# A change to a kernel

A Trainium2 kernel in raw Bass. Each change is traced through the code before it is run; then its result is given, and at the end why.

## The inputs

From the reference program:

~~~python
D_MODEL = 1024
BATCH = 1
SEQ = 512
DEPTH = 2
HEAD_DIM = 64
SWA_HEADS = 6
SWA_KV_HEADS = 2
SWA_GROUP = SWA_HEADS // SWA_KV_HEADS
WINDOW = 128
POOL_WINDOWS = (2, 4, 8, 16)
POOL_GROUP_DIM = 64
POOL_DIM = POOL_GROUP_DIM * len(POOL_WINDOWS)
MLA_HEADS = 6
Q_LORA = 256
KV_LORA = 128
QK_NOPE = 64
QK_ROPE = 32
V_HEAD = 64
QK_HEAD = QK_NOPE + QK_ROPE
ROPE_THETA = 10000.0
Q_BLOCK = 128
N_BUCKETS = 32
MAX_DISTANCE = 128
SWA_Q_DIM = SWA_HEADS * HEAD_DIM
SWA_KV_DIM = SWA_KV_HEADS * HEAD_DIM
MLA_OUT_DIM = MLA_HEADS * V_HEAD
IN_SPLITS = (SWA_Q_DIM, SWA_KV_DIM, SWA_KV_DIM, POOL_DIM, Q_LORA, KV_LORA, QK_ROPE)
IN_DIM = sum(IN_SPLITS)
MIX_DIM = SWA_Q_DIM + POOL_DIM + MLA_OUT_DIM
D_FF = -(-8 * D_MODEL // (3 * 256)) * 256
EPS = 1e-6
CHUNK = 64
MEM_LEN = 256
N_MIXERS = 2
N_A = (DEPTH + 1) // 2
N_B = DEPTH // 2
D_LRU = D_MODEL // 2
LRU_BLOCKS = 8
LRU_BLK = D_LRU // LRU_BLOCKS
CONV_WIDTH = 4
LRU_C = 8.0
FOX_HEADS = 8
FOX_HD = 64
XA_HEADS = 4
XA_HD = 128
def setup_inputs(seed=0):
    out = dict(first_inputs(seed))
    for name, value in second_inputs(seed + 1).items():
        if name != "x":
            out[name + "_2"] = value
    return out
def setup_inputs(seed=0):
    import zlib
    import numpy as np
    out = dict(_drawn_inputs(seed))
    spreads = {}
    factors = {'attn_norm': 3.745,
     'swa_q_gain': 8.0,
     'swa_k_gain': 8.0,
     'swa_sinks': 64.0,
     'pool_scale': 4.257,
     'mla_q_a_gain': 8.0,
     'mla_kv_a_gain': 8.0,
     'mla_q_nope_gain': 8.0,
     'mla_q_rope_gain': 8.0,
     'mla_k_nope_gain': 8.0,
     'mla_k_rope_gain': 8.0,
     'ffn_norm': 2.681,
     'norm_mix_2': 2.982,
     'norm_mem_2': 8.0,
     'xa_q_gain_2': 8.0,
     'xa_k_gain_2': 8.0,
     'b_rgate_2': 26.231,
     'b_igate_2': 27.16,
     'fox_q_gain_2': 22.379,
     'fox_k_gain_2': 24.426,
     'norm_mlp_2': 3.879,
     'conv_b_2': 3.029}
    for name, (base, spread) in spreads.items():
        noise = np.random.default_rng([zlib.crc32(name.encode()), seed]).standard_normal(out[name].shape)
        drawn = base * np.exp(spread * noise) if base else spread * noise
        out[name] = __import__('jax').numpy.asarray(drawn.astype(out[name].dtype))
    for name, factor in factors.items():
        out[name] = (out[name] * factor).astype(out[name].dtype)
    return out
~~~

## The kernel

This version passes the check below. Parts that the changes do not touch are left out, as marked.

~~~python
from contextlib import ExitStack
import numpy as np
import concourse.bass as bass
from concourse import mybir
F32 = mybir.dt.float32
F32R = mybir.dt.float32r
I32 = mybir.dt.int32
ALU = mybir.AluOpType
ACT = mybir.ActivationFunctionType
AX_X = mybir.AxisListType.X
P = 128
D = 1024
T = 512
KT = D // P
TB = T // P
M_MEM = 256
# ... lines 17 to 36 left out
def _columns():
# ... lines 38 to 44 left out
    for l in range(2):
# ... lines 46 to 57 left out
        take(f"mem{l}", 8)
# ... lines 59 to 85 left out
    def up(self, k=1):
        self.n += k
        return self.at()
# ... lines 89 to 91 left out
    def up(self):
        return self.count.at(self.u + 1)
# ... lines 94 to 110 left out
    before = [c.n for c in kept]
# ... lines 112 to 129 left out
class Mixer:
    def __init__(self, kind, name, heads, per_unit, rows, scale, tile0, group, kidx):
        self.kind, self.name, self.heads, self.per_unit = kind, name, heads, per_unit
        self.rows, self.scale, self.tile0, self.group, self.kidx = rows, scale, tile0, group, kidx
# ... lines 134 to 155 left out
    def tile(self, h):
        return self.tile0 + (h if self.name == "xa" else h // 2)
# ... lines 158 to 170 left out
SWA = Mixer("band", "swa", 6, 2, 64, 1.0, 0, 0, None)
# ... lines 172 to 174 left out
def build(nc, a):
    with ExitStack() as ctx:
# ... lines 177 to 186 left out
        x = view("x", X_AT, [KT, T])
        h = view("h", H_AT, [KT, 2, T], F32R)
# ... lines 189 to 223 left out
        def col(name, k=0):
            c = COLS[name] + k
            return vec[:, c:c + 1]
# ... lines 227 to 254 left out
        M_AT, O_AT = A_AT, A_AT + 32768
# ... lines 256 to 272 left out
        up = view("up", O_AT + 40960, [2, T])
# ... lines 274 to 276 left out
        memx = view("memx", M_AT, [KT, M_MEM])
        memh = view("memh", M_AT + 16384, [KT, 2, M_MEM], F32R)
# ... lines 279 to 327 left out
        h_hi_ready = sem("h_hi_ready")
# ... lines 329 to 350 left out
        def segments():
            for l, kind in enumerate(layers):
                j = l % 2
                if kind == "A":
# ... lines 355 to 357 left out
                    yield a["w_down_a"][j], 2 * KT, DOWN_A
                else:
                    yield (a["w_in_r"], N_IN_R, BLOCKS) if kind == "R" else (a["w_in_f"], N_IN_F, BLOCKS)
                    yield a["w_out_b"][j], N_OUT, BLOCKS
                    for half in range(2):
                        yield a["w_up"][j, half], HALF_B // 2, BLOCKS
                        yield a["w_down_b"][j, half], KT, BLOCKS
        block = ctx.enter_context(nc.Block())
        @block.sync
        def _(sp):
# ... lines 368 to 399 left out
            def side_loads(l, kind):
# ... lines 401 to 404 left out
                else:
                    sp.dma_start(memx[:, :, :], a["mem"].rearrange("(k p) t -> p k t", p=P)).then_inc(ld_mem, 16)
# ... lines 407 to 419 left out
            for l, kind in enumerate(layers):
# ... lines 421 to 431 left out
                if kind == "A":
                    bias_loads()
                    bk.close(USES_IN_A)
                    bk.close(SWA.uses())
# ... lines 436 to 464 left out
            for d in range(KT):
                sp.wait_ge(free[d % 2], bk.emptied(d % 2, d // 2))
                sp.dma_start(a["out"][d * P:(d + 1) * P, :], x[:, d, :]).then_inc(st_out, 16)
            sp.wait_ge(st_out, 16 * KT)
        @block.gpsimd
        def _(pool):
# ... lines 471 to 526 left out
            def tsc(out, in0, scale=1.0):
                pool.tensor_scalar(out, in0, scale, 1.0, ALU.mult, ALU.mult).then_inc(hi_done, 1)
                pool.wait_ge(hi_done, hi.up())
            def windows(l):
                pool.wait_ge(up_ready, l + 1)
                pool.wait_ge(ld_invc, 16 * (l + 1))
                def doubled(dst, src, rows, w):
                    tt(dst[rows, w:T], src[rows, w:T], src[rows, 0:T - w], ALU.add)
                    tsc(dst[rows, 0:w], src[rows, 0:w])
                every, high, low = slice(0, P), slice(64, P), slice(0, 64)
                for j in range(2):
# ... lines 538 to 548 left out
                    tsc(dpool[:, j, 0, :], t0)
                    tt(dpool[:, j, 1, :], t0, dpool[:, j, 0, :].bitcast(F32), ALU.subtract)
                    pool.sem_inc(pool_ready, 1)
            def mixed(rows, k, src=None):
# ... lines 553 to 555 left out
                tsc(act[rows, k, 0, :], src)
# ... lines 557 to 559 left out
            def prep(m, u):
                pool.wait_ge(hi_ready, qkh.up())
                s, sk = m.slot(u), m.kslot(u)
                q, n = m.qrows(), m.nkeys()
                tt(ql[s][q, :], t[q, 0, :], qh[s][q, :].bitcast(F32), ALU.subtract)
                for r, (k_hi, k_lo) in key_parts(m, u):
                    tt(k_lo[r, 0:n], t[r, 1, 0:n], k_hi[r, 0:n].bitcast(F32), ALU.subtract)
                pool.sem_inc(qk_ready, 1)
            def attention(m, nxt=None, chunk_at=None, recurrence=False, second_at=None, slot_done=None):
                prep(m, 1)
                for hd in range(m.heads + 2):
                    if m.starts(hd):
                        prep(m, m.starts(hd))
# ... lines 573 to 581 left out
                    if hd == m.heads and nxt:
                        prep(nxt, 0)
# ... lines 584 to 587 left out
            for l, kind in enumerate(layers):
# ... lines 589 to 591 left out
                if kind == "A":
                    bk.close(USES_IN_A)
                    prep(SWA, 0)
                    windows(l)
                    attention(SWA, MLA, 3)
                    attention(MLA, second_at=3, slot_done=7)
                elif kind == "R":
                    bk.close(USES_IN_R)
                    prep(XA, 0)
                    attention(XA, None, 2, True, second_at=4, slot_done=3)
                else:
                    bk.close(USES_IN_F)
                    prep(FOX, 0)
# ... lines 605 to 623 left out
        def _(pe):
# ... lines 625 to 649 left out
            def chunk():
                nonlocal g, fresh
                pe.wait_ge(w_ready, wr.up())
                g += 1
                fresh = True
                return (g - 1) % 2
            def tile(b, s, blk, n, v, wait=None, start=True, stop=True, off=0):
                for k in range(n):
                    if wait is not None:
                        pe.wait_ge(wait.sem, wait.up())
                    hi, lo = v(k + off, 0), v(k + off, 1)
                    last = passes(ps[b][:, 0:hi.shape[-1]], wh[s][:, blk + k, :], wl[s][:, blk + k, :],
                                  hi, lo, start and k == 0, stop and k == n - 1)
                return last
            def lead_pair(b0, b1, s):
                for j, b in enumerate((b0, b1)):
                    for k in range(KT - 1):
# ... lines 667 to 671 left out
                k = KT - 1
# ... lines 673 to 676 left out
            def token_major(b, s, src, tb, width, col=0):
# ... lines 678 to 680 left out
                for k in range(KT):
                    w_hi = wh[s][:, k * per:(k + 1) * per, :].rearrange("p b n -> p (b n)")
                    w_lo = wl[s][:, k * per:(k + 1) * per, :].rearrange("p b n -> p (b n)")
                    last = passes(ps[b][:, col:col + width], src[:, k, 0, cols], src[:, k, 1, cols],
                                  w_hi, w_lo, k == 0, k == KT - 1)
                return last
            def h_rows(k, half):
# ... lines 688 to 702 left out
            def done(last, tt):
                last.then_inc(ready[tt % 4], 1)
            def claim(tt):
                pe.wait_ge(free[tt % 4], bk.emptied(tt % 4, tt // 4 - 1))
                return tt % 4
            pe.wait_ge(consts_ready, 1)
            pe.wait_ge(ld_relb, 16)
            pe.wait_ge(ld_hot, 16)
            for half in range(2):
                pe.matmul(ps[4 + half][0:SWA_HEADS, 0:384], relb[0:32, 0:SWA_HEADS],
                          cst[0:32, C_HOT + 384 * half:C_HOT + 384 * (half + 1)],
                          start=True, stop=True).then_inc(ready[4 + half], 1)
            bk.close({4: 1, 5: 1})
            def in_a():
                lead_pair(claim(0), claim(1), chunk())
                norm_sums(True)
                for c in range(1, 4):
                    s = chunk()
                    for j in range(2):
                        tt = 2 * c + j
                        done(tile(claim(tt), s, 8 * j, KT, h_rows), tt)
                        if tt == 4:
                            pe.wait_ge(free[7], bk.emptied(7))
                            pe.wait_ge(sq_ready, sqr.up())
                            pe.matmul(ps[7][:, :], ones[:, :], sq[:, 0, :], start=True, stop=False).then_inc(sq_used, 1)
                            pe.wait_ge(sq_ready, sqr.up())
                            pe.matmul(ps[7][:, :], ones[:, :], sq[:, 1, :], start=False, stop=True).then_inc(ready[7], 1)
                            pe.wait_ge(free[6], bk.emptied(6))
                            pe.wait_ge(sq_ready, sqr.up())
                            pe.matmul(ps[6][:, :], ones[:, :], sq[:, 0, :], start=True, stop=True).then_inc(ready[6], 1)
                            pe.wait_ge(free[5], bk.emptied(5, -1))
                            gathered(3, 9, slice(64, 96), 5, 3, True, False)
                s = chunk()
                b0 = claim(8)
                for b in range(TB):
# ... lines 738 to 748 stand in the diff
                for b in range(TB):
                    cols = slice(b * P, (b + 1) * P)
                    bb = claim(11 + b)
                    done(passes(ps[bb][:, 0:384], ckvn[:, 0, cols], ckvn[:, 1, cols], w_hi, w_lo, True, True), 11 + b)
                for i in range(3):
                    bb = claim(15 + i)
                    done(passes(ps[bb][:, :], wh[s][:, 8 + i, :], wl[s][:, 8 + i, :], ckvn[:, 0, :], ckvn[:, 1, :],
# ... lines 756 to 765 stand in the diff
                    else:
                        gathered(1, i - 1, slice(0, 96), 5, 10 + i, False, False)
                gathered(1, 5, slice(0, 96), 5, 16, False, True)
                bk.close(late(USES_IN_A))
                return s
            def pooled(s, i):
                pe.wait_ge(pool_ready, poolr.up())
                pe.wait_ge(free[7], bk.emptied(7, i))
                passes(ps[7][:, :], wh[s][:, 12 + i, :], wl[s][:, 12 + i, :], dpool[:, i, 0, :],
                       dpool[:, i, 1, :], True, True).then_inc(ready[7], 1)
            def mem_in(t0, n0, gu, then=None):
                pe.wait_ge(mem_ready, mr.up(KT))
                pe.wait_ge(free[7], bk.emptied(7))
                pe.matmul(ps[7][:, 0:M_MEM], ones[:, :], ssq[:, 0:M_MEM], start=True, stop=True).then_inc(ready[7], 1)
                pe.wait_ge(free[6], bk.emptied(6))
                for b in range(2):
                    last = pe.matmul(ps[6][:, b:b + 1], ssq[:, b * P:(b + 1) * P], ones[:, 0:1],
                                     start=True, stop=True)
                last.then_inc(ready[6], 1)
                for c in range(2):
                    if c and then:
                        then()
                    s = chunk()
                    for j in range(2):
                        tt = t0 + 2 * c + j
                        done(tile(claim(tt), s, 8 * j, KT, lambda k, half: memh[:, k, half, :]), tt)
                pe.wait_ge(free[5], bk.emptied(5, gu - 1))
            def mem_values(t0):
                for c in range(2):
                    s = chunk()
                    for mb in range(2):
                        tt = t0 + 2 * c + mb
                        done(token_major(claim(tt), s, memh, mb, 256), tt)
# ... lines 799 to 801 left out
            def in_r():
                lead_pair(claim(0), claim(1), chunk())
                norm_sums(True)
                for c in range(1, 6):
                    s = chunk()
                    for j in range(2):
                        tt = 2 * c + j
                        done(tile(claim(tt), s, 8 * j, KT, h_rows), tt)
# ... lines 810 to 814 left out
                s = chunk()
                for j in range(4):
                    pe.wait_ge(uc_ready, ucr.up())
                    for gate in range(2):
                        tt = 16 + 2 * j + gate
                        bb = claim(tt)
                        done(passes(ps[bb][:, :], wh[s][:, 4 * gate + j, :], wl[s][:, 4 * gate + j, :],
# ... lines 822 to 826 left out
            def in_f():
                lead_pair(claim(0), claim(1), chunk())
                norm_sums(True)
                for tt in range(2, 9):
                    if tt % 2 == 0:
                        s = chunk()
                    done(tile(claim(tt), s, 8 * (tt % 2), KT, h_rows), tt)
# ... lines 834 to 839 left out
                for c in range(2):
                    s = chunk()
                    for b in range(TB):
                        tt = 9 + 4 * c + b
                        done(token_major(claim(tt), s, h, b, 256), tt)
# ... lines 845 to 847 left out
                for c in range(2):
                    s = chunk()
                    for j in range(2):
                        tt = 17 + 2 * c + j
                        done(tile(claim(tt), s, 8 * j, KT, h_rows), tt)
# ... lines 853 to 865 left out
            def prep(m, u):
                spread_to(6, u, u, m.group)
                if m.name == "swa":
                    if u == 0:
                        spread_to(7, 0, 3, m.group)
                elif m.name == "mla":
                    spread_to(7, 1 + u, 6 + u // 2, m.group)
                elif m.name == "fox":
                    spread_to(7, u, 4 + u, m.group)
                else:
                    spread_to(7, u, u, 64, M_MEM)
            def start(m):
                pe.wait_ge(rs_ready, rsr.up(2 if m.name == "xa" else 1))
                if m.name == "mla":
                    spread_to(7, 0, 9, m.group)
                prep(m, 0)
            def attention(m, vcols, keys, heads=None, nxt=None, s_pool=None):
# ... lines 883 to 981 left out
                prep(m, 1)
                score_rows(0, 0)
                score_rows(0, 1)
                for hd in range(m.heads + 1):
                    if hd + 1 < m.heads:
                        score_rows(hd + 1, 0)
                    if m.starts(hd):
                        prep(m, m.starts(hd))
# ... lines 990 to 1003 left out
            def out_proj(waits):
                def block(s, j, k):
                    return passes(ps[j][:, :], wh[s][:, 8 * j + k, :], wl[s][:, 8 * j + k, :],
                                  act[:, k, 0, :], act[:, k, 1, :], k == 0, k == KT - 1)
                for c in range(N_OUT):
                    s = chunk()
                    for j in range(2):
                        pe.wait_ge(free[j], bk.emptied(j, -1))
                        for k in range(KT - 1 if c == 0 else KT):
# ... lines 1013 to 1017 left out
                    if c == 0:
                        pe.wait_ge(mixed_ready, mixr.up(waits[KT - 1]))
                        for j in range(2):
                            block(s, j, KT - 1).then_inc(ready[j], 1)
# ... lines 1022 to 1024 left out
            def up_body(first):
                def body(i):
                    for s2 in range(2):
                        s = chunk()
# ... lines 1029 to 1034 left out
                        for j in range(2):
                            b = 2 * s2 + j
                            pe.wait_ge(free[b], bk.emptied(b, -1))
                            tile(b, s, 8 * j, KT, h_rows).then_inc(ready[b], 1)
                    bk.close({0: 1, 1: 1, 2: 1, 3: 1})
                return body
            def down_body(chunks, blocks):
                def body(i):
                    for b in range(2):
                        pe.wait_ge(free[b], bk.emptied(b, -1))
                        for c in range(chunks):
                            s = chunk()
# ... lines 1047 to 1051 left out
            for l, kind in enumerate(layers):
                if kind == "A":
                    s_pool = in_a()
                    bias_loaded[0] += 48
                    attention(SWA, lambda hd, j: vos[:, j, 64 * (hd % 2):64 * (hd % 2) + P], TB,
# ... lines 1057 to 1060 left out
                    repeat(pe, kept, KT // 2, down_body(2, DOWN_A), (ar,))
                else:
# ... lines 1063 to 1072 left out
                    for half in range(2):
                        repeat(pe, kept, HALF_B // 4, up_body(half == 0), (hr,))
                        repeat(pe, kept, KT // 2, down_body(1, HALF_B), (ar,))
                bk.close({7: 1})
        @block.scalar
        def _(sc):
# ... lines 1079 to 1090 left out
            def fn(out, in_, f, **kw):
                return sc.activation(out, in_, f, **kw)
            def exp_set():
                sc.preload_act_table_set("natural_log_exp_and_others")
            def stat(b, u, rows, n, scale):
# ... lines 1096 to 1099 left out
                fn(nt[rows, 0, 0:n], ps[b][rows, 0:n], ACT.Ln, scale=scale, bias=col("eps")[rows]).then_inc(act_step, 1)
                sc.wait_ge(act_step, step.up())
                fn(nt[rows, 1, 0:n], nt[rows, 0, 0:n], ACT.Exp, scale=-0.5).then_inc(stat_y, 1)
            def prep(m, u, after=None):
                sc.wait_ge(norm_qk, nqk.up())
                if after is not None:
                    sc.wait_ge(ready[3], bk.filled(3, (2 * after + 1) if m.kind == "causal" else after))
                q, n = m.qrows(), m.nkeys()
                last = fn(qh[m.slot(u)][q, :], t[q, 0, :], ACT.Copy)
                for r, (k_hi, k_lo) in key_parts(m, u):
                    last = fn(k_hi[r, 0:n], t[r, 1, 0:n], ACT.Copy)
                last.then_inc(hi_ready, 1)
            def square_rows(k, b, gains):
                sc.wait_ge(free[b], bk.emptied(b))
                sc.wait_ge(h_ready, hr.at(-1))
                fn(h[:, k, 0, :], x[:, k, :], ACT.Copy, scale=col(gains, k)).then_inc(h_hi_ready, 1)
                fn(sq[:, b, :], x[:, k, :], ACT.Square).then_inc(square_ready, 1)
# ... lines 1117 to 1119 left out
            for dst, c0 in ((ident, C_IDENT), (ones, C_ONES), (ident_r, C_IDENT), (anti_r, C_ANTI), (neg_ones_r, C_ONES),
                            (maskt_r, C_MASKT), (maskq_r, C_MASKQ)):
                fn(dst[:, :], cst[:, c0:c0 + P], ACT.Copy, scale=-1.0 if dst is neg_ones_r else 1.0)
            fn(gather[:, :, :].rearrange("p a n -> p (a n)"), cst[:, C_GATHER:C_GATHER + 256], ACT.Copy)
            last = fn(spread[:, :, :].rearrange("p a n -> p (a n)"), cst[:, C_SPREAD:C_SPREAD + N_SPREAD * P], ACT.Copy)
            last.then_inc(consts_ready, 1)
            sc.wait_ge(ld_x, 16)
            for k in range(KT):
                if k >= 2:
                    sc.wait_ge(h_ready, hr.at(-1))
                fn(h[:, k, 0, :], x[:, k, :], ACT.Copy, scale=col("attn0", k)).then_inc(h_hi_ready, 1)
                fn(sq[:, k % 2, :], x[:, k, :], ACT.Square).then_inc(square_ready, 1)
                hr.n += 1
            sc.wait_ge(turns_ready, 1)
            fn(rev[:, :], ang[:, :], ACT.Sin).then_inc(sines_ready, 1)
            exp_set()
            bk.close({4: 1, 5: 1})
            def squares(order):
# ... lines 1138 to 1149 left out
                    mk = marks[n - 2]
                    if isinstance(mk, int):
                        sc.wait_ge(sq_used, base + mk)
                    else:
                        sc.wait_ge(ready[mk[0]], bk.filled(*mk))
                def square(n, rows, src, width=T):
                    wait_for(n)
                    fn(sq[rows, n % 2, 0:width], src, ACT.Square).then_inc(sq_ready, 1)
                return square
            full = slice(0, P)
            def in_a():
                square = squares(["u", (7, 1), (6, 1), "u", "u", "u", "u", (4, 0)] + ["u"] * 8 + [(5, 0)])
                stat(7, 0, full, T, 1.0 / D)
                stat(6, 0, full, TB, 1.0 / D)
                for n, (src, b, u) in enumerate([(cq[:, 0, :], 0, 0), (cq[:, 1, :], 1, 0), (ckv[:, :], 2, 0)]):
                    sc.wait_ge(free[b], bk.emptied(b, u))
                    square(n, full, src)
                sc.wait_ge(free[3], bk.emptied(3))
                square(3, slice(64, 96), krr[64:96, :])
                stat(7, 1, full, T, 1.0 / 256)
                stat(6, 1, full, T, 1.0 / 128)
                for i in range(4):
                    sc.wait_ge(free[i], bk.emptied(i, 1))
                    square(4 + i, full, swq[:, i, :] if i < 3 else swk[:, :])
                stat(4, 0, slice(0, 32), T, 1.0)
                for b in range(TB):
                    tt = 11 + b
                    sc.wait_ge(ready[tt % 4], bk.filled(tt % 4, tt // 4))
                    fn(vom[:, b, :].rearrange("p (h a c) -> p h a c", h=3, a=3)[:, :, 0::2, :],
                       ps[tt % 4][:, 0:384].rearrange("p (h a c) -> p h a c", h=3, a=2),
                       ACT.Copy).then_inc(free[tt % 4], 1)
                for i in range(3):
                    tt = 15 + i
# ... lines 1183 to 1208 stand in the diff
                    square(i, full, rxq[:, i, :])
                stat(7, 1, full, M_MEM, 1.0 / D)
                stat(6, 1, full, 2, 1.0 / D)
                stat(4, 0, slice(0, 32), T, 1.0)
                for i in range(4):
                    sc.wait_ge(free[i], bk.emptied(i, 3))
                    square(4 + i, full, rxk[:, i, :], M_MEM)
                stat(5, 0, slice(0, 32), M_MEM, 1.0)
                for i in range(4):
                    fn(rg[:, i, :], rg[:, i, :], ACT.Gelu_apprx_tanh).then_inc(gelu_ready, 1)
                for j in range(4):
                    for gate, bias, dst in ((1, "ib", ru), (0, "rb", ra)):
                        tt = 16 + 2 * j + gate
                        sc.wait_ge(ready[tt % 4], bk.filled(tt % 4, tt // 4))
                        fn(dst[:, j, :], ps[tt % 4][:, :], ACT.Sigmoid, bias=col(bias, j)).then_inc(free[tt % 4], 1)
                sc.wait_ge(free[2], bk.emptied(2, 5))
                for j in range(4):
                    fn(rth[:, j, :], ra[:, j, :], ACT.Tanh, scale=csp[:, j:j + 1]).then_inc(act_step, 1)
                    step.up()
                sc.wait_ge(act_step, step.at())
                for j in range(4):
                    fn(ra[:, j, :], ra[:, j, :], ACT.Exp, scale=csn[:, j:j + 1]).then_inc(act_step, 1)
                    step.up()
                sc.wait_ge(act_step, step.at())
                prep(XA, 0)
                for j in range(4):
                    fn(rth[:, j, :], rth[:, j, :], ACT.Sqrt).then_inc(sqrt_ready, 1)
                exp_set()
                bk.close(USES_IN_R)
            def in_f():
                square = squares(["u"] * 7 + [(4, 0)] + ["u"] * 3 + [(4, 1)] + ["u"] * 3 + [(5, 1)])
                stat(7, 0, full, T, 1.0 / D)
                stat(6, 0, full, TB, 1.0 / D)
                sc.wait_ge(fz_ready, 1)
                fn(fa[0:16, :], fz[0:16, :], ACT.Abs).then_inc(act_step, 1)
                sc.wait_ge(act_step, step.up())
# ... lines 1245 to 1251 stand in the diff
                    sc.wait_ge(free[tt % 4], bk.emptied(tt % 4, tt // 4))
                    square(i, full, fq[:, i, :] if i < 4 else fk[:, i - 4, :])
                stat(4, 0, slice(0, 32), T, 1.0)
                for i in range(4):
                    tt = 17 + i
                    sc.wait_ge(free[tt % 4], bk.emptied(tt % 4, tt // 4))
                    square(8 + i, full, fxq[:, i, :])
                stat(4, 1, slice(0, 32), T, 1.0)
                stat(7, 1, full, M_MEM, 1.0 / D)
                stat(6, 1, full, 2, 1.0 / D)
                prep(FOX, 0)
                for i in range(4):
                    tt = 21 + i
                    sc.wait_ge(free[tt % 4], bk.emptied(tt % 4, tt // 4))
                    square(12 + i, full, fxk[:, i, :], M_MEM)
                stat(5, 1, slice(0, 32), M_MEM, 1.0)
                bk.close(USES_IN_F)
            def attention(m, l, nxt=None):
                def exponentials(hd):
                    pt = pts[m.name][hd % 2]
                    if m.kind == "causal":
                        for j in range(TB):
                            b, n = 2 + j % 2, T - j * P
                            sc.wait_ge(ready[b], bk.filled(b, 2 * hd + j // 2))
                            bias = nck[:, j, 2 * hd:2 * hd + 1] if m.name == "fox" else 0.0
                            ins = fn(pt[:, j * T:j * T + n], ps[b][:, 0:n], ACT.Exp, scale=m.scale, bias=bias)
                            ins.then_inc(free[b], 1)
                    else:
                        for j in range(2):
                            n = 384 if m.kind == "band" and j == 1 else T
                            sc.wait_ge(ready[2 + j], bk.filled(2 + j, hd))
                            ins = fn(pt[:, j * T:j * T + n], ps[2 + j][:, 0:n], ACT.Exp, scale=m.scale)
                            ins.then_inc(free[2 + j], 1)
                    if m.name == "swa":
# ... lines 1286 to 1288 left out
                        fn(es[s, :], ps[5][s, :], ACT.Exp, bias=col(f"sink{l}", sink)[s]).then_inc(free[5], 1)
                def reciprocal(hd):
# ... lines 1291 to 1298 left out
                    fn(rt[v, :], src, ACT.Ln).then_inc(act_step, 1)
                    sc.wait_ge(act_step, step.up())
                    fn(rt[v, :], rt[v, :], ACT.Exp, scale=-1.0).then_inc(recip_ready, 1)
                def diagonals(hd, half):
# ... lines 1303 to 1309 left out
                    for i in (0, 1) if half == 0 else (2, 3):
                        ins = fn(dgs[m.name][hd % 2][:, i, :], ident[:, :], ACT.Copy, scale=mx[hd % 2][:, i:i + 1])
# ... lines 1312 to 1314 left out
                prep(m, 1)
                diagonals(0, 1)
                for hd in range(m.heads + 2):
# ... lines 1318 to 1323 left out
                    if m.starts(hd):
                        prep(m, m.starts(hd), hd)
                    if hd == m.heads and nxt:
                        prep(nxt, 0)
# ... lines 1328 to 1330 left out
            def rounded(k, src):
                sc.wait_ge(prod_ready, prod.up())
                dst = act[:, k, 0, :] if isinstance(k, int) else act[:, bass.ds(k, 1), 0, :].rearrange("p a t -> p (a t)")
                fn(dst, src, ACT.Copy).then_inc(act_hi_ready, 1)
            def silu_body(i):
                for s in range(2):
                    sc.wait_ge(free[2 * s], bk.emptied(2 * s))
                    fn(t[:, 2 + s, :], t[:, s, :], ACT.Silu).then_inc(silu_ready, 1)
# ... lines 1339 to 1344 left out
            def row_squares(gains):
                for k in range(KT):
# ... lines 1347 to 1349 left out
            for l, kind in enumerate(layers):
                if kind == "A":
                    in_a()
                    attention(SWA, l, MLA)
                    attention(MLA, l)
                    if l == 0:
                        sc.wait_ge(lam_in, 1)
                        fn(sm[:, 20:24], sm[:, 16:20], ACT.Exp, scale=-1.0).then_inc(lam_out, 1)
# ... lines 1358 to 1382 left out
        def _(dve):
# ... lines 1384 to 1396 left out
            hhi = Count(h_hi_ready, kept)
# ... lines 1398 to 1411 left out
            def tsc(out, in0, s1, s2=None, op0=ALU.mult, op1=ALU.bypass, sig=chain):
                dve.tensor_scalar(out, in0, s1, s2, op0, op1).then_inc(sig.sem, 1)
                dve.wait_ge(sig.sem, sig.up())
# ... lines 1415 to 1417 left out
            def split(src, hi, lo, sig):
                tsc(hi, src, 1.0)
                tt(lo, src, hi.bitcast(F32), ALU.subtract, sig)
            def stat(b, u, rows, n, scale, out, last=sdone):
# ... lines 1422 to 1424 left out
                tsc(v, ps[b][rows, 0:n], scale, EPS, ALU.mult, ALU.add, bk.empties(b, u))
# ... lines 1426 to 1428 left out
            def head_stat(b, u, n, group):
                stat(b, u, slice(0, 32), n, 1.0, t[0:32, 3, 0:n])
                rows = slice(group, group + 32)
                tsc(rsh[rows, 0:n], t[0:32, 3, 0:n], 1.0)
                tsc(t[rows, 2, 0:n], t[0:32, 3, 0:n], 1.0)
                tt(rsl[rows, 0:n], t[rows, 2, 0:n], rsh[rows, 0:n].bitcast(F32), ALU.subtract, rsr)
# ... lines 1435 to 1440 left out
            def normed_rows(k, gains):
                dve.wait_ge(square_ready, sqd.up())
                tt(ssq[:, :], ssq[:, :], sq[:, k % 2, :], ALU.add)
                dve.wait_ge(h_hi_ready, hhi.up())
                stt(h[:, k, 1, :], x[:, k, :], col(gains, k), h[:, k, 0, :].bitcast(F32), ALU.mult, ALU.subtract, hr)
# ... lines 1446 to 1451 left out
            for k in range(KT):
                normed_rows(k, "attn0")
            dve.wait_ge(ld_pos, 16)
            tsc(t[:, 0, :], posi[:, :], 1.0)
            tsc(t[:, 1, :], t[:, 0, :], col("freq"))
            tsc(t[:, 2, :], t[:, 1, :], float(1 / (2 * np.pi)), col("turn"), ALU.mult, ALU.add)
            tsc(t[:, 2, :], t[:, 2, :], 12582912.0, None, ALU.add)
            tsc(t[:, 2, :], t[:, 2, :], 12582912.0, None, ALU.subtract)
# ... lines 1460 to 1464 left out
            tsc(t[:, 1, :], t[:, 1, :], col("phase"), None, ALU.add)
# ... lines 1466 to 1468 left out
            tsc(cs[:, :], rev[:, :], col("sign"))
            for name in ("swaq0", "swaq1", "foxq"):
                tsc(col(name), col(name), HEAD_SCALE)
# ... lines 1472 to 1479 left out
            tsc(exh[six, :], ext[six, :], 1.0)
# ... lines 1481 to 1483 left out
            def decay_rates():
                lam = vec[:, COLS["lam"]:COLS["lam"] + 4]
                tsc(sm[:, 24:28], lam, -1.0)
                dve.tensor_tensor(sm[:, 16:20], sm[:, 24:28], lam, ALU.max).then_inc(lam_in, 1)
                dve.wait_ge(lam_out, 1)
                tsc(sm[:, 28:32], sm[:, 20:24], 2.0, None, ALU.add)
# ... lines 1490 to 1493 left out
                tsc(csp, sm[:, 28:32], 1.0 / 19, 1.0 / 17, ALU.mult, ALU.add)
                for odd in (15, 13, 11, 9, 7, 5, 3, 1):
                    tt(csp, csp, sm[:, 28:32], ALU.mult)
                    tsc(csp, csp, 1.0 / odd, None, ALU.add)
                tt(csp, csp, sm[:, 20:24], ALU.mult)
                tsc(sm[:, 24:28], sm[:, 24:28], 0.0, 4.0, ALU.max, ALU.mult)
                stt(csp, csp, 8.0, sm[:, 24:28], ALU.mult, ALU.add)
                tsc(csn, csp, -2.0)
            def evac(b, u, dst, rows=full, width=T):
                dve.wait_ge(ready[b], bk.filled(b, u))
                tt(dst, ps[b][rows, 0:width], rstd[rows, 0:width], ALU.mult, bk.empties(b, u))
            def in_a(l):
                tsc(cgk[:, :], cs[:, :], col(f"mlakr{l}"))
                stat(7, 0, full, T, 1.0 / D, rstd[:, :])
                stat(6, 0, full, TB, 1.0 / D, rtok)
                evac(0, 0, cq[:, 0, :])
                evac(1, 0, cq[:, 1, :])
                evac(2, 0, ckv[:, :])
                evac(3, 0, krr[64:P, :], slice(64, P))
                tt(krp[64:96, :], krr[64:96, :], cgk[64:96, :], ALU.mult)
                tt(t[64:96, 0, :], krr[96:P, :], cgk[96:P, :], ALU.mult)
                tt(krp[64:96, :], krp[64:96, :], t[64:96, 0, :], ALU.add)
                dve.wait_ge(sq_ready, sqr.n + 4)
                tsc(cgq[:, :], cs[:, :], col(f"mlaq{l}"))
                dve.memset(vom[:, :, :].rearrange("p b n -> p (b n)"), 1.0).then_inc(dve_step, 1)
                dve.wait_ge(dve_step, chain.up())
                dve.memset(vos[:, :, :].rearrange("p b n -> p (b n)"), 1.0).then_inc(dve_step, 1)
                dve.wait_ge(dve_step, chain.up())
                evac(0, 1, swq[:, 0, :])
                stat(7, 1, full, T, 1.0 / 256, t[:, 1, :])
                for k in range(2):
                    stt(t[:, 0, :], cq[:, k, :], col(f"cq{l}", k), t[:, 1, :], ALU.mult, ALU.mult)
                    split(t[:, 0, :], cqn[:, k, 0, :], cqn[:, k, 1, :], chain if k == 0 else lat)
                stat(6, 1, full, T, 1.0 / 128, t[:, 1, :])
                stt(t[:, 0, :], ckv[:, :], col(f"ckv{l}"), t[:, 1, :], ALU.mult, ALU.mult)
                split(t[:, 0, :], ckvn[:, 0, :], ckvn[:, 1, :], lat)
                evac(1, 1, swq[:, 1, :])
                evac(2, 1, swq[:, 2, :])
                evac(3, 1, swk[:, :])
                dve.wait_ge(ready[0], bk.filled(0, 2))
                for b in range(TB):
                    tsc(vos[:, b, :].rearrange("p (a c) -> p a c", a=3)[:, 0::2, :],
# ... lines 1536 to 1544 stand in the diff
                if l == 0:
                    dve.wait_ge(st_ext, 32)
                for i in range(MLA_HEADS):
                    b, u = (18 + i) % 4, (18 + i) // 4
                    dve.wait_ge(ready[b], bk.filled(b, u))
                    dve.wait_ge(sq_ready, s0 + 12 + i)
                    tt(qc[0:96, i, :], ps[b][0:96, :], cgq[0:96, :], ALU.mult)
                    tt(ts[64:96, :], ps[b][96:P, :], cgq[96:P, :], ALU.mult, bk.empties(b, u))
                    tt(qc[64:96, i, :], qc[64:96, i, :], ts[64:96, :], ALU.add)
                sqr.n += 17
                bk.close(late(USES_IN_A))
            def mixed_out():
                if mixo.n >= 2:
                    dve.wait_ge(mixed_ready, mixs.at(-1))
                mixs.n += 1
                return sq[:, mixo.n % 2, :]
            def pooled(l, j):
                dve.wait_ge(ready[7], bk.filled(7, 1 + j))
                tsc(up[:, j, :], ps[7][:, :], col(f"pools{l}", j), sig=bk.empties(7, 1 + j))
            def mem_row(j, k):
# ... lines 1565 to 1571 stand in the diff
                stat(7, 1, full, M_MEM, 1.0 / D, scale[:, 0:M_MEM])
                stat(6, 1, full, 2, 1.0 / D, rtokm)
            def mem_keys(t0, xk, scale):
                for i in range(4):
                    b, u = (t0 + i) % 4, (t0 + i) // 4
                    dve.wait_ge(ready[b], bk.filled(b, u))
                    tt(xk[:, i, :], ps[b][:, 0:M_MEM], scale[:, 0:M_MEM], ALU.mult, bk.empties(b, u))
            def mem_values(t0, xv, i):
                b, u = (t0 + i) % 4, (t0 + i) // 4
                dve.wait_ge(ready[b], bk.filled(b, u))
                c, mb = i // 2, i % 2
                tsc(xv[:, mb, c * 256:(c + 1) * 256], ps[b][:, 0:256], rtokm[:, mb:mb + 1], sig=bk.empties(b, u))
            def in_r(j):
                stat(7, 0, full, T, 1.0 / D, rstd[:, :])
                stat(6, 0, full, TB, 1.0 / D, rtok)
                dve.memset(ssq[:, 0:M_MEM], 0.0).then_inc(dve_step, 1)
                dve.wait_ge(dve_step, chain.up())
                for i in range(12):
                    dst = (ru, rg, rxq)[i // 4]
# ... lines 1591 to 1598 stand in the diff
                head_stat(5, 0, M_MEM, 64)
                bk.close(EARLY_IN)
                start(XA, 2)
                for i in range(4):
                    mem_values(24, rxv, i)
                bk.close(late(USES_IN_R))
            def recurrence(i):
                dve.wait_ge(sqrt_ready, sqrtr.up())
                w, hs = nt[:, 0, :], nt[:, 1, :]
                stt(w, ra[:, i, :], 1.0, rth[:, i, :], ALU.add, ALU.mult)
                tt(w, w, ru[:, i, :], ALU.mult)
                tt(w, w, uc[:, i, :], ALU.mult)
                dve.tensor_tensor_scan(hs, ra[:, i, :], w, 0.0, ALU.mult, ALU.add).then_inc(dve_step, 1)
                dve.wait_ge(dve_step, chain.up())
                dve.wait_ge(gelu_ready, gel.up())
                dst = mixed_out()
                tt(dst, hs, rg[:, i, :], ALU.mult, mixo)
            def conv(i):
                tsc(uc[:, i, :], ru[:, i, :], col("convw", 12 + i), col("convb", i), ALU.mult, ALU.add)
                for back in (1, 2, 3):
                    w = col("convw", 4 * (3 - back) + i)
                    stt(uc[:, i, back:T], ru[:, i, 0:T - back], w, uc[:, i, back:T], ALU.mult, ALU.add)
                split(uc[:, i, :], uch[:, i, 0, :], uch[:, i, 1, :], ucr)
            def in_f(j):
                dve.memset(vof[:, :, :].rearrange("p b n -> p (b n)"), 1.0).then_inc(dve_step, 1)
                dve.wait_ge(dve_step, chain.up())
                stat(7, 0, full, T, 1.0 / D, rstd[:, :])
                stat(6, 0, full, TB, 1.0 / D, rtok)
                r = slice(0, 16)
                evac(0, 0, fz[r, :], r)
                dve.tensor_scalar(fz[r, :], fz[r, :], col("bf")[r], None, ALU.add).then_inc(fz_ready, 1)
                dve.wait_ge(fz_ready, 1)
                dve.wait_ge(fl_ready, 1)
# ... lines 1632 to 1637 left out
                tsc(fch[r, :], fa[r, :], -1.0)
# ... lines 1639 to 1646 left out
                tsc(nck[:, :, :].rearrange("p b n -> p (b n)"), ps[5][:, 0:64], 1.0, sig=bk.empties(5, 0))
                for c in range(2):
                    for b in range(TB):
# ... lines 1650 to 1653 left out
                        tsc(dst, src, rtok[:, b:b + 1], sig=bk.empties(n % 4, n // 4))
                head_stat(4, 0, T, 0)
# ... lines 1656 to 1658 left out
                tsc(rsh[32:64, :], t[0:32, 3, :], 1.0)
                tsc(t[32:64, 2, :], t[0:32, 3, :], 1.0)
# ... lines 1661 to 1667 left out
                head_stat(5, 1, M_MEM, 64)
                bk.close(late(USES_IN_F))
            tq, tk = t[:, 0, :], t[:, 1, :]
            def prep(m, l, u):
                dve.wait_ge(ready[6], bk.filled(6, u))
                if nqk.n:
                    dve.wait_ge(qk_ready, nqk.at())
                rows = slice(0, 96) if m.name == "mla" else full
                if m.name == "mla":
                    tt(tq[rows, :], qc[rows, u, :], ps[6][rows, :], ALU.mult, bk.empties(6, u))
                else:
                    src, g = {"swa": (swq, f"swaq{l}"), "fox": (fq, "foxq"),
                              "xa": (rxq if layers[l] == "R" else fxq, f"xaq{l - 2}")}[m.name]
                    stt(tq, src[:, u, :], col(g), ps[6][:, :], ALU.mult, ALU.mult, bk.empties(6, u))
                if m.name == "swa":
                    if u == 0:
                        dve.wait_ge(ready[7], bk.filled(7))
                        stt(tk, swk[:, :], col(f"swak{l}"), ps[7][:, :], ALU.mult, ALU.mult, bk.empties(7, 0))
                elif m.name == "mla":
                    dve.wait_ge(ready[7], bk.filled(7, 1 + u))
                    r = slice(64 * (u % 2), 64 * (u % 2) + 64)
                    stt(tk[0:64, :], kraw[r, u // 2, :], col(f"mlak{l}")[r], ps[7][r, :], ALU.mult, ALU.mult,
                        bk.empties(7, 1 + u))
                elif m.name == "fox":
                    dve.wait_ge(ready[7], bk.filled(7, u))
                    if u == 1:
                        halves(key_tiles["fox"][1])
                    stt(tk, fk[:, u, :], col("foxk"), ps[7][:, :], ALU.mult, ALU.mult, bk.empties(7, u))
                else:
                    dve.wait_ge(ready[7], bk.filled(7, u))
                    xk, n = rxk if layers[l] == "R" else fxk, M_MEM
                    stt(tk[:, 0:n], xk[:, u, :], col(f"xak{l - 2}"), ps[7][:, 0:n], ALU.mult, ALU.mult,
                        bk.empties(7, u))
                dve.sem_inc(norm_qk, 1)
                nqk.up()
# ... lines 1703 to 1710 left out
            def start(m, l):
                if m.name in ("swa", "fox"):
                    halves(key_tiles[m.name][0])
                if m.name == "mla":
                    dve.wait_ge(ready[7], bk.filled(7, 0))
                    for s in range(2):
                        zero(kh[s], slice(96, P))
                        zero(kl[s], slice(96, P))
                    r = slice(64, 96)
                    tt(ts[r, :], krp[r, :], ps[7][r, :], ALU.mult, bk.empties(7, 0))
                    for s in range(2):
                        split(ts[r, :], kh[s][r, :], kl[s][r, :], chain)
                prep(m, l, 0)
            def attention(m, l, nxt=None):
                def maxima(hd, half):
# ... lines 1726 to 1741 left out
                    if m.name == "swa":
                        dve.wait_ge(free[b], bk.emptied(b, hd))
                        two_mx = mxs[:, 2 * half:2 * half + 2]
                        dve.tensor_scalar(two_mx, two_mx, col(f"sink{l}", 3 * (hd % 2) + hd // 2), None,
# ... lines 1746 to 1760 left out
                prep(m, l, 1)
                maxima(0, 1)
                if m.name == "swa":
                    head_stat(5, -1, T, 32)
                for hd in range(m.heads + 2):
                    if hd + 1 < m.heads:
                        maxima(hd + 1, 0)
                    if m.starts(hd):
                        prep(m, l, m.starts(hd))
# ... lines 1770 to 1784 left out
            def resid(gains):
# ... lines 1786 to 1788 left out
                for k in range(KT):
# ... lines 1790 to 1818 left out
            for l, kind in enumerate(layers):
                if kind == "A":
                    in_a(l)
                    attention(SWA, l, MLA)
# ... lines 1823 to 1898 left out
def vectors(v):
# ... lines 1900 to 1912 left out
    for l in range(2):
# ... lines 1914 to 1926 left out
        put(f"mem{l}", v["norm_mem_2"][l])
# ... lines 1928 to 1955 left out
def kernel(**inputs):
# ... lines 1957 to 1965 left out
    gate, up = v["w_gate"], v["w_up"]
# ... lines 1967 to 1970 left out
    arrays = {
# ... lines 1972 to 1978 left out
        "mem": v["mem_2"][0].T,
# ... lines 1980 to 2005 left out
~~~

## The check

Each version is built for the chip and then run in the instruction-level simulator with its race detector on. The run must end, and the outputs must be finite and agree with the reference within bounds. A version can fail by a data race, a semaphore race, a deadlock, NaN or inf, wrong values, a read of memory that it has not written, or a refusal by the build. The simulator fills memory that was never written with NaN and refuses most reads of bytes that still belong to an earlier tile.

## Change 1, to the kernel above

~~~diff
--- before.py
+++ after.py
@@ -738,11 +738,11 @@
                     last = token_major(b0, s, h, b, P, col=b * P)
                 done(last, 8)
                 done(tile(claim(9), s, 8, KT, h_rows), 9)
+                s = chunk()
+                done(tile(claim(10), s, 0, KT, h_rows), 10)
                 pe.wait_ge(free[4], bk.emptied(4, -1))
                 for i in range(4):
                     gathered(0, i, slice(0, P), 4, 4 + i, i == 0, i == 3)
-                s = chunk()
-                done(tile(claim(10), s, 0, KT, h_rows), 10)
                 pe.wait_ge(lat_ready, lat.up(2))
                 w_hi = wh[s][:, 11:14, :].rearrange("p b n -> p (b n)")
                 w_lo = wl[s][:, 11:14, :].rearrange("p b n -> p (b n)")
@@ -756,10 +756,11 @@
                                 True, True), 15 + i)
                     if i:
                         gathered(0, 5 + i, slice(0, P), 5, 7 + i, False, False)
+                s = chunk()
                 bk.close(EARLY_IN)
-                start(SWA)
-                s = chunk()
                 for i in range(MLA_HEADS):
+                    if i == 2:
+                        start(SWA)
                     done(tile(claim(18 + i), s, 2 * i, 2, lambda k, half: cqn[:, k, half, :]), 18 + i)
                     if i == 0:
                         gathered(0, 8, slice(0, P), 5, 10, False, False)
@@ -1183,26 +1184,28 @@
                     sc.wait_ge(ready[tt % 4], bk.filled(tt % 4, tt // 4))
                     square(8 + i, full, ps[tt % 4][:, :])
                     fn(kraw[:, i, :], ps[tt % 4][:, :], ACT.Copy).then_inc(free[tt % 4], 1)
-                prep(SWA, 0)
                 for i in range(MLA_HEADS):
+                    if i == 2:
+                        prep(SWA, 0)
                     tt = 18 + i
                     sc.wait_ge(ready[tt % 4], bk.filled(tt % 4, tt // 4))
                     square(11 + i, slice(0, 96), ps[tt % 4][0:96, :])
                 stat(5, 0, slice(0, 32), T, 1.0)
                 bk.close(USES_IN_A)
-            def mem_squares():
+            def mem_squares(j):
                 sc.wait_ge(ld_mem, 16 * mem_loads[0])
                 for k in range(KT):
                     if k >= 2:
                         sc.wait_ge(mem_ready, mr.at(-1))
                     fn(sq[:, k % 2, 0:M_MEM], memx[:, k, :], ACT.Square).then_inc(square_ready, 1)
+                    fn(memh[:, k, 0, :], memx[:, k, :], ACT.Copy, scale=col(f"mem{j}", k)).then_inc(h_hi_ready, 1)
                     mr.n += 1
             mem_loads = [0]
             def in_r():
                 square = squares(["u", "u", "u", (4, 0), "u", "u", "u", (5, 0)])
                 stat(7, 0, full, T, 1.0 / D)
                 stat(6, 0, full, TB, 1.0 / D)
-                mem_squares()
+                mem_squares(0)
                 sc.wait_ge(mem_ready, mr.at())
                 for i in range(4):
                     sc.wait_ge(free[i], bk.emptied(i, 2))
@@ -1245,7 +1248,7 @@
                 fn(fe[0:16, :], fa[0:16, :], ACT.Exp, scale=-1.0).then_inc(act_step, 1)
                 sc.wait_ge(act_step, step.up())
                 fn(fa[0:16, :], fe[0:16, :], ACT.Ln, bias=col("one")[0:16]).then_inc(fl_ready, 1)
-                mem_squares()
+                mem_squares(1)
                 sc.wait_ge(mem_ready, mr.at())
                 for i in range(8):
                     tt = 1 + i
@@ -1536,9 +1539,9 @@
                         ps[0][:, b * P:(b + 1) * P].rearrange("p (a c) -> p a c", a=2), rtok[:, b:b + 1],
                         sig=chain if b < TB - 1 else bk.empties(0, 2))
                 evac(1, 2, up[:, 0, :])
-                head_stat(4, 0, T, 0)
                 evac(2, 2, up[:, 1, :])
                 dve.sem_inc(up_ready, 1)
+                head_stat(4, 0, T, 0)
                 bk.close(EARLY_IN)
                 start(SWA, l)
                 s0 = sqr.n
@@ -1565,7 +1568,7 @@
                 c = f"mem{j}"
                 dve.wait_ge(square_ready, sqd.up())
                 tt(ssq[:, 0:M_MEM], ssq[:, 0:M_MEM], sq[:, k % 2, 0:M_MEM], ALU.add)
-                tsc(memh[:, k, 0, :], memx[:, k, :], col(c, k))
+                dve.wait_ge(h_hi_ready, hhi.up())
                 stt(memh[:, k, 1, :], memx[:, k, :], col(c, k), memh[:, k, 0, :].bitcast(F32),
                     ALU.mult, ALU.subtract, mr)
             def mem_out(scale):
@@ -1591,8 +1594,8 @@
                     evac(i % 4, i // 4, dst[:, i % 4, :])
                     if i < KT:
                         mem_row(j, i)
-                    if 4 <= i < 8:
-                        conv(i - 4)
+                    if i >= 5 and i % 2:
+                        conv((i - 5) // 2)
                 mem_out(t[:, 1, :])
                 head_stat(4, 0, T, 32)
                 mem_keys(12, rxk, t[:, 1, :])
~~~

### Trace

1. The diff, in order.
 - PE `in_a`: `chunk()` and tile 10 (bank 2) now run before the four `gathered` calls into bank 4.
 - PE `in_a`: the last `chunk()` precedes `bk.close(EARLY_IN)`. `start(SWA)` (banks 6 and 7, `rs_ready`) runs at i == 2, after tiles 18 and 19.
 - ScalarE `in_a`: `prep(SWA, 0)` moves to i == 2, after `square(11)` and `square(12)`.
 - ScalarE `mem_squares(j)`: now also writes `memh[:, k, 0, :]` and increments `h_hi_ready`. Callers pass 0 and 1.
 - VectorE `in_a`: `head_stat(4, 0, T, 0)` moves behind `evac(2, 2, ...)` and the increment of `up_ready`.
 - VectorE `mem_row`: the `tsc` into `memh` hi becomes a wait on `h_hi_ready`.
 - VectorE `in_r`: `conv(0..3)` moves from i = 4..7 to i = 5, 7, 9, 11.

2. Can tile 10 stall before the gathers? `claim(10)` waits for `bk.emptied(2, 1)`, which is VectorE `evac(2, 1, swq[:, 2, :])`. VectorE reaches it after `stat(7, 1)` and `stat(6, 1)`, which rest on squares 0 to 2. PE consumed those at `tt == 4`. No gather of squares 4..7 lies on that path.

3. ScalarE at that point: `square(4)` and `square(5)` wait on marks 2 and 3, `(6, 1)` and "u", both served at `tt == 4`. `square(6)` waits for the use of square 4, now after tile 10. Tile 10 needs only VectorE and a chunk, so ScalarE waits longer but does not stop. The sequence of gathers is still 4, 5, 6, 7, so the `sq_used` numbers hold.

4. The moved `head_stat(4)`: `evac(2, 2)` needs tile 10, now ahead of the bank 4 gathers, so the new VectorE order matches PE's. `lat_ready` is signalled before both. `claim(14)` wants `bk.emptied(2, 2)`, now given without waiting for bank 4. GpSimd is told `up_ready` sooner, but runs `prep(SWA, 0)` before `windows(l)`, and that needs `hi_ready`, later than `head_stat`. The `up` rows were written by evacuations that waited for completion.

5. Does the earlier last `chunk()` make a cycle through weight preparation? The producer of `w_ready` is left out. If GpSimd took part, its last input chunk would have to precede `attention(SWA, ...)`, because `prep(m, 1)` there needs ScalarE's attention, after tile 18. The printed branch starts with `prep(SWA, 0)` and `windows(l)`; no printed line there ahead of `attention(SWA, ...)` prepares a chunk. The slot for chunk 7 was last used by chunk 5, and tile 10 of chunk 6 follows all those reads. No cycle is visible.

6. The MLA loop on PE.
 - i = 0: `claim(18)` is bank 2, needing tile 14, freed by ScalarE's `vom` copy. Then square 10 is gathered.
 - i = 1: `claim(19)` is bank 3, needing tile 15, freed by the `kraw` copy. Then `gathered(1, 0, ..., 5, 11)` needs `square(11)`.
 - i = 2: `start(SWA)`, then tile 20 in bank 0, which needs tile 16, also freed by ScalarE.
 - i = 4: `claim(22)` needs tile 18 emptied by VectorE.

7. ScalarE beside it: `square(11)` waits for tile 18 and square 9's use. `square(12)` waits for tile 19 and square 10's use. Only then does `prep(SWA, 0)` wait on `norm_qk`. PE needs square 11 to reach `start`, and that lies before the prep. VectorE sits in `start(SWA, l)` until banks 6 and 7 are filled at i == 2, then sends `norm_qk`. ScalarE continues to `square(13)`, which PE wants at i = 3. VectorE empties tile 18 after `start`, two trips before `claim(22)` needs it. The suspected deadlock does not form; i == 2 is early enough.

8. Bank 5 holds an open group across `start(SWA)`. The Trainium skill's PSUM page says a first matmul clears written bits only for its own bank and quadrants. `start` writes banks 6 and 7, so bank 5's sum survives. `bk.close(EARLY_IN)` still precedes `start` and `claim(18)`, so their counts keep the same base.

9. Is there a new race with `t`? VectorE's i = 0 trip waits only for `square(11)`, now before ScalarE's prep reads `t[q, 0, :]`. The trip writes `qc` and `ts`, whose addresses are left out. In the version before, GpSimd's `prep` read `t` rows 0 and 1 and `qh` with nothing ordering it against that trip. An alias of `ts` or `qc` with those bytes would already have raced in a kernel that passed under the detector. The next `t[:, 0, :]` write is in VectorE `prep`, behind `qk_ready`.

10. `nt` is rewritten by ScalarE `stat(5, 0)` after the loop. ScalarE has passed the `norm_qk` wait by then, so VectorE has finished `head_stat(4)`. `rsh` and `rsl` for the first group are complete at `rs_ready`; the later head stat in SWA attention uses rows from 32.

11. `memh` hi: ScalarE issues Square with `square_ready`, then Copy with `h_hi_ready`, eight times. VectorE waits on each once per row through `hhi.up()`, then its `stt` reads hi and increments `mem_ready`. PE reads `memh` after `mr.up(KT)`, so both halves are ordered. Eight increments meet eight counted waits, leaving the norm rows in step, unless a left-out line counts `h_hi_ready` elsewhere. The k >= 2 wait on `mem_ready` still covers `sq`.

12. Operands: the destination is F32R in SBUF, the source fp32, the scale a [128, 1] column, the same form as `square_rows`. `take(f"mem{l}", 8)` gives both names 8 columns. `f"xaq{l - 2}"` puts R at layer 2 and F at layer 3, so `l % 2` gives 0 and 1, matching VectorE's `f"mem{j}"`.

13. Is ScalarE's earlier write of `memh` safe against old bytes? It spans 8*2*256*4 = 16384 bytes from `M_AT + 16384`. ScalarE first passes `stat(7, 0, ...)`, which waits for this layer's PE norm sums, after the previous layer's down projection. The TensorE page says matmuls complete in program order, so earlier PE reads are over. In `in_f`, VectorE's forget-gate work after `fl_ready` can now run beside this write. The addresses of `fz`, `fa` and `fch` are left out, so no overlap can be shown.

14. `conv`: (5-5)//2 = 0 and (11-5)//2 = 3, so all four run. `ru[:, 0..3]` was evacuated at i = 0..3. PE takes the gate tiles per `uc_ready`, and ScalarE overwrites `ru[:, j, :]` only from those tiles, after `conv(j)` has read it. `uch` and `memh` were both live before, so they are disjoint. PE's tiles 2..11 do not need `uc_ready`, so the later convs hold nothing up.

15. Weighing: the moved PE and ScalarE blocks close without a cycle, and counts match. The riskiest new access is ScalarE's write of `memh[:, k, 0, :]`. Its reader is closed by `dve.wait_ge(h_hi_ready, hhi.up())`; older PE readers are closed by the `stat(7, 0, ...)` wait. The remaining doubt is a hidden alias in `in_f`, which would be a data race. The forecast is a pass.

Verdict before the run: it passes the check (chance of passing: 78 in 100).

### Result

The version passed the check. It also gave the right result on a Trainium2 chip.

## Why change 1 passed

A near version deadlocked:

~~~text
DeadlockException: Deadlock detected!
simulate(): machine quiescent with 16 timeline(s) still parked — deadlock:
  Core 0: ACT waits for DVE, DVE waits for PE, PE waits for ACT.
  The program has branches, so an instruction said to be still to come may never run.
  Core 0: ACT is stuck at I-10869 (Activation, kernel.py:1093): norm_qk (Sem156) is 0 and must be >= 1. DVE I-12856 (EventSemaphore, just before kernel.py:1412) would add 1, but comes 3 instructions after I-12851, where DVE is stuck; 29 more instructions would add to it.
  Core 0: DVE is stuck at I-1
~~~

From that version to this one:

~~~diff
--- before.py
+++ after.py
@@ -1185,6 +1185,7 @@
                     square(8 + i, full, ps[tt % 4][:, :])
                     fn(kraw[:, i, :], ps[tt % 4][:, :], ACT.Copy).then_inc(free[tt % 4], 1)
-                prep(SWA, 0)
                 for i in range(MLA_HEADS):
+                    if i == 2:
+                        prep(SWA, 0)
                     tt = 18 + i
                     sc.wait_ge(ready[tt % 4], bk.filled(tt % 4, tt // 4))
~~~

The change could most easily have broken at the late `start(SWA)`. PE now calls it at `i == 2`, and before that the `i = 1` trip runs `gathered(1, i - 1, slice(0, 96), 5, 10 + i, False, False)`, whose square 11 comes from ScalarE's `square(11 + i, ...)` at `i = 0`.

The near version differs only in keeping ScalarE's `prep(SWA, 0)` before the loop. There ScalarE waits on `norm_qk` before it has made square 11. VectorE increments `norm_qk` at the end of its own `prep`, which first waits on `ready[6]` and, for `swa`, `ready[7]`. PE fills those only in `start(SWA)`, behind the gather. The message gives this ring: "ACT waits for DVE, DVE waits for PE, PE waits for ACT", with `norm_qk` 0 where 1 is needed and DVE three instructions short of its increment. The exact DVE and PE waits are cut off, so banks 6 and 7 and the gather of square 11 are the likely ones.

`if i == 2: prep(SWA, 0)` on ScalarE puts squares 11 and 12 first, so PE reaches `start(SWA)`, VectorE signals `norm_qk`, and ScalarE goes on to square 13 for PE's `i = 3` trip. The rule comes from the code's in-order waits; the message confirms the ring of engines and ScalarE's wait on `norm_qk`.

The trace in hindsight. The forecast was right. Steps 6 and 7 decided it: square 11 must precede PE's `start(SWA)`, and ScalarE's move to `i == 2` allows that. Step 12 rested on a guess: `f"xaq{l - 2}"` does not itself show which of layers 2 and 3 is R; the correct values support the gain numbering. Step 5 rested on the left-out `w_ready` producer, step 9 on left-out addresses plus an argument from the earlier kernel, step 11 on left-out uses of `h_hi_ready`, and step 13 on the addresses of `fz`, `fa` and `fch`. The simulator pass reports no deadlock, count fault or race from these in the checked program. The chip run separately gave the right result.

To carry over. When a block that fills banks for a cross-engine handshake moves later on one engine, list what that engine must receive before the new place, and check that each waiting engine produces its share of it before its own wait.
